# A change to a kernel

A Trainium2 kernel in raw Bass. Each change is traced through the code before it is run; then its result is given, and at the end why.

## The inputs

From the reference program:

~~~python
D_MODEL = 1024
BATCH = 1
SEQ = 128
DEPTH = 2
DEC_BATCH = 1
DEC_SEQ = 512
PAST_LEN = 256
GRID_W = 64
Q_BLOCK = 128
ROPE_THETA = 10000.0
EPS = 1e-6
N_MOD = 6
HEAD_DIM = 64
MIX_W = D_MODEL
MLA_HEADS = 6
MLA_NOPE = 32
MLA_ROPE = 32
MLA_V = 64
KV_RANK = 128
GQA_HEADS = 6
GQA_KV_HEADS = 2
GQA_GROUP = GQA_HEADS // GQA_KV_HEADS
DIFF_HEADS = 4
DIFF_QK = 32
DIFF_V = 64
MLA_W = MLA_HEADS * MLA_V
GQA_W = GQA_HEADS * HEAD_DIM
DIFF_W = DIFF_HEADS * DIFF_V
IN_SIZES = (MLA_HEADS * (MLA_NOPE + MLA_ROPE), KV_RANK, MLA_ROPE,
            GQA_HEADS * HEAD_DIM, GQA_KV_HEADS * HEAD_DIM, GQA_KV_HEADS * HEAD_DIM,
            DIFF_HEADS * 2 * DIFF_QK, DIFF_HEADS * 2 * DIFF_QK, DIFF_HEADS * DIFF_V)
IN_COLS = sum(IN_SIZES)
N_GROUPS = 4
EXPERTS_PER_GROUP = 4
N_EXPERTS = N_GROUPS * EXPERTS_PER_GROUP
TOP_K = 2
D_FF_EXPERT = 256
kernel_name = 'hybrid_diffusion_prefix_trunk_step'
~~~

The reference program's inputs, by name, type and shape:

~~~text
x_prompt: float32 [1, 128, 1024]
x_sample: float32 [1, 512, 1024]
c: float32 [1, 1024]
cache_mla_ckv: float32 [1, 2, 256, 128]
cache_mla_krope: float32 [1, 2, 256, 32]
cache_gqa_k: float32 [1, 2, 256, 2, 64]
cache_gqa_v: float32 [1, 2, 256, 2, 64]
cache_diff_k: float32 [1, 2, 256, 4, 2, 32]
cache_diff_v: float32 [1, 2, 256, 4, 64]
c_ctx: float32 [1024]
norm1_g: float32 [2, 1024]
norm2_g: float32 [2, 1024]
w_mod: float32 [2, 1024, 6144]
b_mod: float32 [2, 6144]
w_in: float32 [2, 1024, 1952]
mla_kv_norm_g: float32 [2, 128]
mla_w_uk: float32 [2, 128, 6, 32]
mla_w_uv: float32 [2, 128, 6, 64]
gqa_q_norm_g: float32 [2, 64]
gqa_k_norm_g: float32 [2, 64]
diff_lambda: float32 [2, 4, 32]
diff_norm_g: float32 [2, 64]
w_out: float32 [2, 1024, 1024]
moe_w_group: float32 [2, 1024, 4]
moe_b_group: float32 [2, 4]
moe_w_router: float32 [2, 1024, 16]
moe_b_router: float32 [2, 16]
moe_w_gate: float32 [2, 16, 1024, 256]
moe_w_up: float32 [2, 16, 1024, 256]
moe_w_down: float32 [2, 16, 256, 1024]
final_norm_g: float32 [1024]
~~~

## The kernel

This version passes the check below. Parts that the changes do not touch are left out, as marked.

~~~python
from contextlib import ExitStack, nullcontext
import numpy as np
import concourse.bass as bass
from concourse import mybir
F32 = mybir.dt.float32
I32 = mybir.dt.int32
ALU = mybir.AluOpType
ACT = mybir.ActivationFunctionType
AX = mybir.AxisListType
P = 128
D = 1024
KC = D // P
DEPTH = 2
T_CTX, T_LAT, PAST = 128, 512, 256
NT = (T_CTX + T_LAT) // P
EPS = 1e-6
GRID_W = 64
ROPE_THETA = 10000.0
RANK = 128
HM, HG, GKV, GJ, HD = 6, 6, 2, 3, 4
FF = 256
# ... lines 22 to 30 stand in the diff
KCOL = [0, 128, 768, 256, 384, 512, 640]
SEEN = [0, 1, 3, 4, 5, 6]
KEYS = NU * P
# ... lines 34 to 48 left out
    return 512 + 128 * (u - 6), 576 + 128 * (u - 6)
WO_COLS = [(0, 384), (384, 768), (768, 1024)]
# ... lines 51 to 66 stand in the diff
SLOT_AT = {u[:3]: u[3] for u in USES}
USE_BEFORE = [max((h for h in range(g) if USES[h][3] == u[3]), default=None) for g, u in enumerate(USES)]
USE_CUM = [16 * sum({"moe": 0, "out": 4}.get(v[0], 1) for v in USES[:g + 1] if v[3] == u[3])
           for g, u in enumerate(USES)]
def trunk(nc, a, o):
# ... lines 72 to 77 left out
    with ctx:
        def sb(name, cols, dt=F32):
            return ctx.enter_context(nc.sbuf_tensor(name, [P, cols], dt))
        def sem(name):
            return ctx.enter_context(nc.semaphore(name))
        x = sb("x", NT * D)
        hT_region = sb("hT_region", KC * NT * P)
        ring = sb("ring", RING * 4096)
        arena = sb("arena", 6 * KEYS + NU * 768 + NT * D)
        qT = sb("qT", 2 * D)
# ... lines 88 to 108 left out
        cond_e = sb("cond_e", KC * 2)
        silu_c = sb("silu_c", KC * 2)
# ... lines 111 to 134 stand in the diff
        slot = [ring[:, s * 4096:(s + 1) * 4096] for s in range(RING)]
        kT = arena[:, 0:6 * KEYS].rearrange("p (j n) -> p j n", j=6)
        V0 = 6 * KEYS
        V = arena[:, V0:V0 + NU * 768].rearrange("p (u n) -> p u n", u=NU)
        Q0 = V0 + NU * 768
# ... lines 140 to 150 stand in the diff
               for s in range(2)]
        y_in = [[v[:, 1024 * k:1024 * (k + 1)] for k in range(2)]
                for v in (hT_region[:, 0:2048], hT_region[:, 2048:4096], arena[:, V0 + 4 * 768:V0 + 4 * 768 + 2048],
                          arena[:, Q0 + D:Q0 + 3 * D], arena[:, Q0 + 3 * D:Q0 + 5 * D])]
# ... lines 155 to 170 left out
        hidT = [work[:, 1024 + 256 * s:1024 + 256 * (s + 1)].rearrange("p (c n) -> p c n", c=2)
                for s in range(2)]
        ss1, rs1 = small[:, 0:5], small[:, 5:10]
        ss9, rs9 = small[:, 10:19], small[:, 20:29]
        inv9 = small[:, 30:39]
        lam4 = small[:, 86:90]
        lam = small[:, 90:91]
# ... lines 178 to 183 stand in the diff
            if j < MOD_FIRST:
                r = 32 * (j // 2)
# ... lines 186 to 192 left out
        def mod_bank(j):
            return 2 + j % 2 if j < MOD_FIRST else 1 + 2 * (j % 2)
# ... lines 195 to 202 stand in the diff
        s_cond = sem("s_cond")
        s_modbias = sem("s_modbias")
# ... lines 205 to 214 left out
        s_hg = [[sem(f"s_hg{l}_{s}") for s in range(2)] for l in range(DEPTH)]
        s_yout = [[sem(f"s_yout{l}_{s}") for s in range(2)] for l in range(DEPTH)]
        s_yin = [sem(f"s_yin{t}") for t in range(NT)]
        s_fill = sem("s_fill")
# ... lines 219 to 224 left out
        mod_evac = sem("mod_evac")
# ... lines 226 to 241 left out
        qt_done = sem("qt_done")
# ... lines 243 to 261 left out
        wo_done = sem("wo_done")
# ... lines 263 to 277 left out
        r_rows = sem("r_rows")
        idx_ready = sem("idx_ready")
        experts_ready = sem("experts_ready")
        gt_done = [sem(f"gt_done{l}") for l in range(DEPTH)]
        gt_evac_d = [sem(f"gt_evac_d{l}") for l in range(DEPTH)]
        gt_evac_a = [sem(f"gt_evac_a{l}") for l in range(DEPTH)]
        gu_done = [sem(f"gu_done{l}") for l in range(DEPTH)]
        sig_done = [sem(f"sig_done{l}") for l in range(DEPTH)]
        hid_ready = [sem(f"hid_ready{l}") for l in range(DEPTH)]
        ht_done = [sem(f"ht_done{l}") for l in range(DEPTH)]
        ht_evac = [sem(f"ht_evac{l}") for l in range(DEPTH)]
        dn_done = [sem(f"dn_done{l}") for l in range(DEPTH)]
# ... lines 290 to 304 left out
        def key_norm_rows(pool, l, t, rsqrt):
            pool.wait_ge(ss9_ready, l * NT + t + 1)
            rsqrt(rs9, ss9, 9).then_inc(rs9_ready, 1)
            if t == 0:
# ... lines 309 to 311 left out
                for dst, src in (
# ... lines 313 to 318 left out
                    pool.dma_start(dst, src).then_inc(s_ctxout, 16)
        def y_copy_a(act, l, i):
            with if_used(act, i):
                act.wait_ge(dn_done[l], i + 1)
                y_buffer_free(act, l, i)
                act.activation(y_out[i % 2][:, 512:1024], ps[:, 6, :], ACT.Copy).then_inc(y_evac_a[l], 1)
        def y_buffer_free(eng, l, i):
            if i >= 2:
                eng.wait_ge(s_yout[l][i % 2], 16 * (i // 2))
# ... lines 328 to 334 stand in the diff
        def rt(n, base=work):
            v = base[:, RT[0]:RT[0] + n]
            RT[0] += n
            return v
        def v3(v, n):
            return v.rearrange("p (t n) -> p t n", n=n)
        def v4(v):
            return v.rearrange("p (t g e) -> p t g e", t=NT, g=NGRP)
        r_gm, r_gs, r_gex, r_gtop = rt(5), rt(20), rt(20), rt(5)
        r_t1, r_t2, r_t3, r_og = rt(20), rt(20), rt(5), rt(20)
# ... lines 345 to 354 stand in the diff
        @block.sync
        def _(sp):
            for k, src in enumerate((a["c_ctx"], a["c"][0])):
                sp.dma_start(cond[:, k * KC:(k + 1) * KC], src.rearrange("(p c) -> p c", c=KC)).then_inc(s_cond, 16)
            def slot_free(g):
                uk, ul, ui, _ = USES[USE_BEFORE[g]]
                if uk == "mod":
                    sp.wait_ge(mod_done, ul * N_MOD + ui + 1)
                elif uk == "in":
                    sp.wait_ge(z_done, ul * 4 * NT + 4 * (NT - 1) + ui + 1)
                    if ui == 3:
# ... lines 366 to 408 stand in the diff
                if kind == "in" and i < 2 and l >= 1:
                    sp.wait_ge(s_yin[i], l * 32)
                if USE_BEFORE[g] is not None:
                    slot_free(g)
                if kind == "out":
                    c0, c1 = WO_COLS[i]
                    wo, dst = a["w_out"][l], to[:, 0:KC * (c1 - c0)].rearrange("p (c n) -> p c n", c=KC)
                    for rows, p0, c_ in ((wo[0:384], 0, 0), (wo[384:576], 0, 3), (wo[576:768], 64, 3),
# ... lines 417 to 419 left out
                        sp.dma_start(dst[p0:p0 + np_, c_:c_ + nc_, :],
                                     rows.rearrange("(c p) n -> p c n", p=np_)[:, :, c0:c1]
                                     ).then_inc(w_landed[at], 16)
                    continue
                name, (c0, c1) = {"mod": ("w_mod", (i * 512, (i + 1) * 512)), "in": ("w_in", BLK[min(i, 3)])}[kind]
                sp.dma_start(to[:, 0:KC * (c1 - c0)].rearrange("p (c n) -> p c n", c=KC),
                             a[name][l].rearrange("(p c) n -> p c n", c=KC)[:, :, c0:c1]
                             ).then_inc(w_landed[at], 16)
        @block.gpsimd
        def _(pool):
            dma = pool.dma_start
            for v in (ident[:], wuk[:], sel64[:], k_tok[:]):
# ... lines 432 to 461 stand in the diff
            pool.memset(sel64[64:128, 1:2], 1.0 / 64)
            pool.drain()
            pool.sem_inc(c_const, 1)
            dma(x_t[0], a["x_prompt"][0]).then_inc(s_x0, 16)
            roots = [0]
            def rsqrt(out, v, n):
                pool.tensor_scalar(v, v, EPS, None, ALU.add).then_inc(eps_in, 1)
# ... lines 469 to 471 left out
            def mod_store(l, j):
                pool.wait_ge(mod_evac, l * N_MOD + j + 1)
# ... lines 474 to 515 left out
            dma(rope[:].rearrange("p (t n) -> p t n", t=NT),
                a["rope_table"].rearrange("(t p) n -> p t n", p=P)).then_inc(s_rope, 16)
            norm1_root(0, 0)
            pool.wait_ge(w_landed[0], 32)
# ... lines 520 to 525 stand in the diff
                for k in range(2):
                    dma(mod_rows[l, k], a["b_mod"][l]).then_inc(s_modbias, 16)
            for l in range(DEPTH):
# ... lines 529 to 545 left out
                def factors(t):
# ... lines 547 to 552 left out
                    pool.tensor_tensor(fac[:, 12:16], msv[:], rec1[:], ALU.mult).then_inc(fac_ready, 1)
# ... lines 554 to 557 left out
                def rows(dst, j):
                    for k in range(2):
                        dma(dst[:, k, :], row_b(mod_rows[l, k, j * D:(j + 1) * D], D)
                            ).then_inc(s_bcast, 16)
                for t in range(NT - 1):
                    squares(t)
# ... lines 564 to 571 stand in the diff
                dma(gate1l, row_b(mod_rows[l, 1, 2 * D:3 * D], D)).then_inc(s_gate1, 16)
                rows(b2b, 3)
# ... lines 574 to 576 left out
                dma(gate2c, row_b(mod_rows[l, 0, 5 * D:6 * D], D)).then_inc(s_gate2, 16)
                for t in range(NT):
# ... lines 579 to 581 left out
                    dma(h_rows[t * P:(t + 1) * P, :], h2).then_inc(s_hout, 16)
                pool.wait_ge(slots_ready, l + 1)
# ... lines 584 to 590 stand in the diff
                        pool.wait_ge(y_evac_a[l], i + 1)
                        dma(y_rows[i * P:(i + 1) * P, :], y_out[i % 2]).then_inc(s_yout[l][i % 2], 16)
                load_tiles_used(pool, l)
                for i in range(N_ET):
                    with if_used(pool, i):
                        if i < 2:
                            pool.wait_ge(wo_done, l * 15 + 15)
# ... lines 598 to 628 left out
            def y_leaves(t):
                pool.wait_ge(f_out, t + 1)
                dst = o["y_prompt"][0] if t == 0 else o["y_sample"][0, (t - 1) * P:t * P, :]
# ... lines 632 to 641 left out
        def _(act):
# ... lines 643 to 651 left out
            def norm1_sums(l, t):
# ... lines 653 to 660 left out
                act.activation(xn[t % 2], x_t[t], ACT.Square, scale=D ** -0.5,
                               accum_out=ss1[:, t:t + 1]).then_inc(ss1_ready, 1)
# ... lines 663 to 682 left out
            def final_sums(t):
                act.wait_ge(x_ready, (DEPTH - 1) * NT + t + 1)
                act.activation(work[:, 1024 * (t % 2):1024 * (t % 2 + 1)], x_t[t], ACT.Square, scale=D ** -0.5,
                               accum_out=ssf[:, t:t + 1]).then_inc(f_ss, 1)
                act.drain()
            for l in range(DEPTH):
# ... lines 689 to 735 left out
                def probs(k, m):
# ... lines 737 to 741 left out
                    act.activation(v, v, ACT.Exp, bias=negm[:, 2 * (k % 3) + m:2 * (k % 3) + m + 1], scale=-1.0,
                                   accum_out=sums[:, c:c + 1]).then_inc(exp_done, 1)
                def probsT(k, b):
                    t, p = divmod(k, N_PR)
                    u = UNIT_OF[p]
                    to = prT[u % 2]
# ... lines 748 to 780 left out
                def norm2_sums(t):
# ... lines 782 to 785 left out
                    act.activation(h2, x_t[t], ACT.Square, scale=D ** -0.5,
                                   accum_out=ss2[:, t:t + 1]).then_inc(ss2_ready, 1)
# ... lines 788 to 803 left out
                def rows_in(i):
                    with if_used(act, i):
                        act.wait_ge(gt_done[l], i + 1)
                        if i >= 2:
                            act.wait_ge(gu_done[l], i - 1)
                        act.activation(hgT[i % 2][:, 4:8, :], ps[:, 1, :].rearrange("p (c n) -> p c n", c=4),
                                       ACT.Copy).then_inc(gt_evac_a[l], 1)
# ... lines 811 to 844 left out
        def _(dve):
            tt, ts, stt, cp = dve.tensor_tensor, dve.tensor_scalar, dve.scalar_tensor_tensor, dve.tensor_copy
            red = dve.tensor_reduce
# ... lines 848 to 870 left out
            for l in range(DEPTH):
# ... lines 872 to 1019 left out
                def difference(k):
# ... lines 1021 to 1029 left out
                    to = p1
                    if p in (6, 8):
                        to = dbuf if t else dctx
# ... lines 1033 to 1078 left out
                def x_add(t, b):
                    c0, c1 = WO_COLS[b]
# ... lines 1081 to 1087 stand in the diff
                    tt(x_t[t][:, c0:c1], x_t[t][:, c0:c1], xo_tmp[:, 0:c1 - c0], ALU.add).then_inc(xo_done, 1)
                    dve.drain()
# ... lines 1090 to 1153 left out
                tt(r_d, r_m2, r_m1, ALU.subtract).then_inc(r_sub, 1)
                first_of(v3(r_es2, 4), r_m2, r_o2)
                for O_, o_ in ((r_O1, r_o1), (r_O2, r_o2)):
                    tt(v4(O_), v3(r_og, 4).unsqueeze(3).to_broadcast([P, NT, NGRP, EPG]),
# ... lines 1158 to 1168 stand in the diff
                dve.drain()
# ... lines 1170 to 1199 stand in the diff
                red(r_sl[:, 0:NT], v3(r_O1, NE), AX.X, ALU.add)
                red(r_sl[:, NT:2 * NT], v3(r_O2, NE), AX.X, ALU.add)
# ... lines 1202 to 1208 stand in the diff
                tt(tile_hot, by_tile(r_tl), tiles, ALU.is_ge)
                dve.drain()
                red(r_tl, tile_hot, AX.X, ALU.add)
# ... lines 1212 to 1217 left out
                tt(place_hot, r_sl.unsqueeze(2).to_broadcast([P, 2 * NT, P]),
                   lane[:].unsqueeze(1).to_broadcast([P, 2 * NT, P]), ALU.is_equal)
                tok = tok_id[:].unsqueeze(2).to_broadcast([P, NT, N_ET])
# ... lines 1221 to 1226 stand in the diff
                dve.drain()
                tt(r_den, r_den, r_gtop, ALU.mult)
                dve.drain()
# ... lines 1230 to 1237 stand in the diff
                        if i >= 2:
                            dve.wait_ge(gu_done[l], i - 1)
                        cp(hgT[i % 2][:, 0:4, :], ps[:, 0, :].rearrange("p (c n) -> p c n", c=4)).then_inc(gt_evac_d[l], 1)
# ... lines 1241 to 1253 left out
                def hiddenT(i):
                    with if_used(dve, i):
                        dve.wait_ge(ht_done[l], i + 1)
                        if i >= 2:
                            dve.wait_ge(dn_done[l], i - 1)
                        cp(hidT[i % 2], ps[:, 4, 0:FF].rearrange("p (c n) -> p c n", c=2)).then_inc(ht_evac[l], 1)
                def y_copy(i):
                    with if_used(dve, i):
                        dve.wait_ge(dn_done[l], i + 1)
                        y_buffer_free(dve, l, i)
                        cp(y_out[i % 2][:, 0:512], ps[:, 5, :]).then_inc(y_evac_d[l], 1)
                load_tiles_used(dve, l)
                rows_in(0)
# ... lines 1267 to 1276 stand in the diff
                    add_experts(l, t)
                    if l == DEPTH - 1 and t >= 2:
# ... lines 1279 to 1282 left out
        def _(pe):
            mm = pe.matmul
            def tr(out, in_):
                return pe.transpose(out, in_, ident[:])
            pe.sem_inc(k2_done, 1)
            pe.sem_inc(hT_evac, 1)
# ... lines 1289 to 1303 left out
            def mod_T(l):
# ... lines 1305 to 1307 left out
                for j in range(2):
                    if j == 1:
                        pe.wait_ge(modT_done, 2 * l + 1)
                    for c in range(KC):
                        at = 2 * (KC * j + c)
# ... lines 1313 to 1342 left out
            for l in range(DEPTH):
                w_slots = {}
                def landed(kind, i):
# ... lines 1346 to 1402 left out
                def scores(k):
                    t, p = divmod(k, N_PR)
                    block_, plane, rows, n, _ = pair_of(p)
# ... lines 1406 to 1582 left out
                last.then_inc(r_rows, 1)
                def rows_T(i):
                    with if_used(pe, i):
                        pe.wait_ge(s_hg[l][i % 2], 16 * (i // 2 + 1))
                        if i >= 1:
                            pe.wait_ge(gt_evac_d[l], i)
                            pe.wait_ge(gt_evac_a[l], i)
                        else:
                            pe.wait_ge(xo_done, l * 15 + 15)
                        for c in range(KC):
# ... lines 1593 to 1611 stand in the diff
                        if i >= 1:
                            pe.wait_ge(ht_evac[l], i)
                        for c in range(2):
                            last = tr(ps[:, 4, c * P:(c + 1) * P], hid[i % 2][:, c:FF:2])
# ... lines 1616 to 1639 stand in the diff
                        down(i - 1)
# ... lines 1641 to 1649 left out
def _rope_table():
# ... lines 1651 to 1654 left out
    row, col = (n // GRID_W).astype(np.float32), (n % GRID_W).astype(np.float32)
# ... lines 1656 to 1668 left out
def kernel(**inputs):
# ... lines 1670 to 1672 left out
    arrays, a, o = {}, {}, {}
# ... lines 1674 to 1679 stand in the diff
    for name, shape in _OUTS:
        o[name] = nc.dram_tensor(f"out_{name}", shape, F32, kind="ExternalOutput").ap()
# ... lines 1682 to 1684 left out
~~~

## The check

Each version is built for the chip and then run in the instruction-level simulator with its race detector on. The run must end, and the outputs must be finite and agree with the reference within bounds. A version can fail by a data race, a semaphore race, a deadlock, NaN or inf, wrong values, a read of memory that it has not written, or a refusal by the build. The simulator fills memory that was never written with NaN and refuses most reads of bytes that still belong to an earlier tile.

## Change 1, to the kernel above

~~~diff
--- before.py
+++ after.py
@@ -22,9 +22,13 @@
 NE, NGRP, EPG = 16, 4, 4
 BLK = [(0, 512), (512, 928), (928, 1440), (1440, 1952)]
 N_PAIR = 2 * NT * P
-N_ET = (N_PAIR + NE * (P - 1)) // P
+HALF = P // 2
+N_ET = ((N_PAIR + NE * HALF) // HALF - 1 + 1) // 2
+N_HALF = 2 * N_ET
+C_MAX = NT * P // HALF
 N_SLOT = N_ET * P
 MIN_ET = -(-N_PAIR // P)
+EI_SLOT, EI_NEW, EI_A, EI_FORM, EI_USED = N_HALF, 2 * N_HALF, 3 * N_HALF, 3 * N_HALF + N_ET, 4 * N_HALF
 N_SMALL_IN = 20
 N_SMALL_FIRST = 12
 NU = 2 + NT
@@ -51,16 +55,30 @@
 RING = 4
 N_MOD = 12
 MOD_FIRST = 4
+LATE = (3, 2, 0, 1)
+EVEN_SLOTS = (LATE[0], LATE[2])
+def step_tables():
+    at = [LATE[x % RING] for x in range(NE)] + [0]
+    a, form = [], []
+    for x in range(NE):
+        odd, even = (x, x + 1) if x % 2 else (x + 1, x)
+        a += [at[x], at[odd]]
+        form += [2, EVEN_SLOTS.index(LATE[even % RING])]
+    out = np.zeros((2, 2, NE), np.float32)
+    for k, g in enumerate((a, form)):
+        for x in range(NE - 1):
+            out[k, 1, x] = g[2 * x + 1] - g[2 * x]
+            out[k, 0, x] = g[2 * x + 2] - g[2 * x + 1]
+    return out
 def ring_uses():
-    late = (3, 2, 0, 1)
     uses = [("mod", 0, j, j) for j in range(MOD_FIRST)]
     for l in range(DEPTH):
         uses += [("in", l, b, b) for b in range(len(BLK))]
         uses += [("mod", l, j, (j - MOD_FIRST) % 3) for j in range(MOD_FIRST, N_MOD)]
         uses += [("out", l, b, (b + N_MOD - MOD_FIRST) % 3) for b in range(len(WO_COLS))]
         if l + 1 < DEPTH:
-            uses += [("mod", l + 1, j, late[j]) for j in range(MOD_FIRST)]
-        uses += [("moe", l, i, late[i % RING]) for i in range(N_ET)]
+            uses += [("mod", l + 1, j, LATE[j]) for j in range(MOD_FIRST)]
+        uses += [("moe", l, e, LATE[e]) for e in range(RING)]
     return uses
 USES = ring_uses()
 USE_AT = {u[:3]: g for g, u in enumerate(USES)}
@@ -111,24 +129,20 @@
         modrow = sb("modrow", 2 * 512)
         modcol = sb("modcol", 2 * 2 * KC)
         small = sb("small", 160)
-        negh = sb("negh", 16)
         sums = sb("sums", 2 * MAPS)
-        fac = sb("fac", 16)
         rec1 = sb("rec1", 4)
         msv = sb("msv", 4)
         negm = sb("negm", 6)
         coef = sb("coef", 2)
         desc = sb("desc", 4)
-        k128 = sb("k128", NT)
-        le = sb("le", NE * NE)
         lt = sb("lt", NT * NT)
-        iota_t = sb("iota_t", N_ET)
         rout_w = sb("rout_w", 2 * NT)
         tok_id = sb("tok_id", NT)
         lane = sb("lane", P)
+        lane_w = sb("lane_w", 64)
         slots_i = sb("slots_i", 2 * NT, I32)
         idx = sb("idx", N_ET, I32)
-        experts_i = sb("experts_i", N_ET + 1, I32)
+        experts_i = sb("experts_i", EI_USED + 1, I32)
         ps = ctx.enter_context(nc.psum_tensor("ps", [P, 8, 512], F32))
         x_t = [x[:, t * D:(t + 1) * D] for t in range(NT)]
         hT = hT_region[:].rearrange("p (c n) -> p c n", c=KC)
@@ -140,11 +154,11 @@
         q_tok = [arena[:, Q0 + t * D:Q0 + (t + 1) * D] for t in range(NT)]
         gate1c, gate1l = arena[:, 1024:2048], arena[:, 0:1024]
         b2b = arena[:, 2048:4096].rearrange("p (k n) -> p k n", k=2)
-        gate2c = arena[:, 4096:5120]
+        gate2c = qT[:, 0:D]
         gain_f = arena[:, 0:1024]
-        gain_b = q_tok[1]
+        gain_b = q_tok[4]
         a2b = arena[:, Q0 + 2 * D:Q0 + 4 * D].rearrange("p (k n) -> p k n", k=2)
-        w_dn = [arena[:, 9216 + 2048 * s:9216 + 2048 * (s + 1)] for s in range(2)]
+        DN0 = 4096
         y_out = [arena[:, 13312 + 1024 * s:13312 + 1024 * (s + 1)] for s in range(2)]
         hg = [hT_region[:, 1024 * s:1024 * (s + 1)] for s in range(2)]
         hgT = [hT_region[:, 2048 + 1024 * s:2048 + 1024 * (s + 1)].rearrange("p (c n) -> p c n", c=KC)
@@ -178,6 +192,12 @@
         neglam = small[:, 91:92]
         ss2, rs2 = small[:, 104:109], small[:, 109:114]
         ssf, rsf = small[:, 114:119], small[:, 119:124]
+        fac, negh = small[:, 39:55], small[:, 55:71]
+        slot_step = small[:, 124:140]
+        by_step = lane_w[:, 0:64].rearrange("p (k n) -> p k n", k=2)
+        k64 = small[:, 140:150]
+        iota_t = lane[:, 0:N_HALF]
+        two = lane[:, 0:N_HALF:2]
         k_view = [k_tok[:, 640 * s:640 * (s + 1)] for s in range(2)]
         gate2l = modrow[:, 0:D]
         def mod_rows_of(j):
@@ -195,8 +215,10 @@
         mod_c = modcol[:].rearrange("p (j k c) -> p j k c", j=2, k=2)
         silu_v = silu_c[:].rearrange("p (k c) -> p k c", k=2)
         w_landed = [sem(f"w_landed{s}") for s in range(RING)]
+        wgu_first = [sem(f"wgu_first{e}") for e in range(RING)]
+        wd_first = [sem(f"wd_first{e}") for e in range(RING)]
         wgu_landed = [[sem(f"wgu_landed{l}_{s}") for s in range(RING)] for l in range(DEPTH)]
-        wd_landed = [[sem(f"wd_landed{l}_{s}") for s in range(2)] for l in range(DEPTH)]
+        wd_landed = [[sem(f"wd_landed{l}_{s}") for s in range(RING)] for l in range(DEPTH)]
         s_setup_dma = sem("s_setup_dma")
         s_small = sem("s_small")
         s_vcache = sem("s_vcache")
@@ -328,7 +350,7 @@
         tiles_used = {}
         def load_tiles_used(eng, l):
             eng.wait_ge(experts_ready, l + 1)
-            tiles_used[eng] = eng.value_load(experts_i[0:1, N_ET:N_ET + 1], min_val=MIN_ET, max_val=N_ET)
+            tiles_used[eng] = eng.value_load(experts_i[0:1, EI_USED:EI_USED + 1], min_val=MIN_ET, max_val=N_ET)
         def if_used(eng, i):
             return eng.If(tiles_used[eng] > i) if i >= MIN_ET else nullcontext()
         RT = [0]
@@ -345,10 +367,13 @@
         r_sel, r_es, r_m1, r_m2, r_o1, r_o2 = rt(80), rt(20), rt(5), rt(5), rt(20), rt(20)
         r_es2, r_d, r_ex2, r_den = rt(20), rt(5), rt(5), rt(5)
         r_O1, r_O2, r_M = rt(80), rt(80), rt(80)
-        r_cn, r_rank, r_big, r_add = rt(80), rt(80), rt(400), rt(80)
+        r_cn, r_rank, r_big, r_add = rt(80), rt(80), rt(N_HALF * NE), rt(80)
         r_c, r_nt, r_incl, r_excl = rt(16), rt(16), rt(16), rt(16)
-        r_sl, r_tl, r_ex = rt(2 * NT), rt(2 * NT), rt(N_ET)
+        r_sl, r_tl, r_ex = rt(2 * NT), rt(2 * NT), rt(N_HALF)
+        r_at, r_one, r_two, r_used = rt(N_HALF), rt(N_HALF), rt(N_ET), rt(1)
+        r_par, r_lim, r_steps, r_le = rt(NE // 2), rt(NE), rt(2 * N_ET), rt(NE * NE)
         assert RT[0] <= 2048
+        r_wide = hT_region[:, 4352:4352 + N_HALF * NE]
         tile_hot = hT_region[:, 2048:2048 + 2 * NT * N_ET].rearrange("p (k i) -> p k i", i=N_ET)
         pair_tok = hT_region[:, 2560:2560 + 2 * NT * N_ET].rearrange("p (k i) -> p k i", i=N_ET)
         place_hot = hT_region[:, 3072:3072 + 2 * NT * P].rearrange("p (k n) -> p k n", n=P)
@@ -366,43 +391,59 @@
                         sp.wait_ge(pv_done, (ul + 1) * NUT)
                 elif uk == "out":
                     sp.wait_ge(wo_done, ul * 15 + 3 * (NT - 1) + ui + 1)
-                elif USES[g][0] == "moe":
-                    sp.wait_ge(gu_done[ul], ui + 1)
                 else:
-                    for tile in range(ui % RING, ui + 1, RING):
-                        if tile >= MIN_ET - RING:
-                            with if_used(sp, tile):
-                                sp.wait_ge(gu_done[ul], tile + 1)
-            def tile_expert(l, i):
-                return sp.snap(l * NE + sp.value_load(experts_i[0:1, i:i + 1], min_val=0, max_val=NE - 1))
-            def down_weights(l, i):
+                    for step in range(MIN_ET - 1, N_ET):
+                        with if_used(sp, step):
+                            sp.wait_ge(gu_done[ul], step + 1)
+            def gate_up_weights(l, e, to, landed):
+                dst = to.rearrange("p (c k n) -> p c k n", c=KC, k=2)
+                for k, name in enumerate(("moe_w_gate", "moe_w_up")):
+                    sp.dma_start(dst[:, :, k, :], a[name].rearrange("l e (p c) f -> (l e) p c f", c=KC)[e]
+                                 ).then_inc(landed, 16)
+            def down_weights(l, e, to, landed):
+                sp.dma_start(to.rearrange("p (c n) -> p c n", c=2),
+                             a["moe_w_down"].rearrange("l e (p c) n -> (l e) p c n", c=2)[e]).then_inc(landed, 16)
+            def first_of_expert(u):
+                return sp.If(sp.value_load(experts_i[0:1, EI_NEW + u:EI_NEW + u + 1], min_val=0, max_val=1) > 0)
+            def expert_and_slot(l, u):
+                e = sp.value_load(experts_i[0:1, u:u + 1], min_val=0, max_val=NE - 1)
+                at = sp.value_load(experts_i[0:1, EI_SLOT + u:EI_SLOT + u + 1], min_val=0, max_val=RING - 1)
+                return sp.snap(l * NE + e), at
+            def gate_up_of_step(l, i):
                 with if_used(sp, i):
-                    if i >= 2:
-                        sp.wait_ge(dn_done[l], i - 1)
-                    else:
-                        sp.wait_ge(wo_done, l * 15 + 15)
-                    sp.dma_start(w_dn[i % 2].rearrange("p (c n) -> p c n", c=2),
-                                 a["moe_w_down"].rearrange("l e (p c) n -> (l e) p c n", c=2)[tile_expert(l, i)]
-                                 ).then_inc(wd_landed[l][i % 2], 16)
+                    sp.wait_ge(gu_done[l], i - 1)
+                    for u in (2 * i, 2 * i + 1):
+                        with first_of_expert(u):
+                            e, at = expert_and_slot(l, u)
+                            gate_up_weights(l, e, ring[:, bass.ds(sp.snap(at * 4096), 4096)],
+                                            wgu_landed[l][u % RING])
+                        with sp.Else():
+                            sp.sem_inc(wgu_landed[l][u % RING], 32)
+            def down_of_step(l, i):
+                with if_used(sp, i):
+                    sp.wait_ge(dn_done[l], i - 1)
+                    for u in (2 * i, 2 * i + 1):
+                        with first_of_expert(u):
+                            e, at = expert_and_slot(l, u)
+                            down_weights(l, e, arena[:, bass.ds(sp.snap(at * 2048 + DN0), 2048)],
+                                         wd_landed[l][u % RING])
+                        with sp.Else():
+                            sp.sem_inc(wd_landed[l][u % RING], 16)
             for g, (kind, l, i, at) in enumerate(USES):
-                if kind == "moe" and i == 0:
-                    load_tiles_used(sp, l)
-                if kind == "moe" and i == 1:
-                    sp.wait_ge(s_hg[l][0], 16)
                 to = slot[at]
                 if kind == "moe":
-                    with if_used(sp, i):
-                        slot_free(g)
-                        dst = to.rearrange("p (c k n) -> p c k n", c=KC, k=2)
-                        e = tile_expert(l, i)
-                        for k, name in enumerate(("moe_w_gate", "moe_w_up")):
-                            sp.dma_start(dst[:, :, k, :],
-                                         a[name].rearrange("l e (p c) f -> (l e) p c f", c=KC)[e]
-                                         ).then_inc(wgu_landed[l][i % RING], 16)
-                    if i >= 1:
-                        down_weights(l, i - 1)
-                    if i == N_ET - 1:
-                        down_weights(l, i)
+                    slot_free(g)
+                    gate_up_weights(l, l * NE + i, to, wgu_first[i])
+                    if i == 0:
+                        sp.wait_ge(wo_done, l * 15 + 15)
+                    down_weights(l, l * NE + i, arena[:, DN0 + 2048 * at:DN0 + 2048 * (at + 1)], wd_first[i])
+                    if i == RING - 1:
+                        load_tiles_used(sp, l)
+                        for step in range(2, N_ET + 1):
+                            if step < N_ET:
+                                gate_up_of_step(l, step)
+                            if step > 2:
+                                down_of_step(l, step - 1)
                     continue
                 if kind == "in" and i == 0 and l == 0:
                     sp.wait_ge(w_landed[2], 16)
@@ -432,30 +473,29 @@
                 pool.memset(v, 0.0)
             pool.memset(tri[:], 1.0)
             pool.memset(ones[:], 1.0)
-            pool.memset(le[:], 1.0)
             pool.memset(lt[:], 1.0)
-            pool.memset(negh[:], -0.5)
+            pool.memset(negh, -0.5)
             pool.memset(inv9[:, 0:1], 1.0 / RANK)
             pool.memset(inv9[:, 1:9], 1.0 / 64)
             pool.iota(desc[:], pattern=[[-1, 4]], base=4, channel_multiplier=0,
                       allow_small_or_imprecise_dtypes=True)
-            pool.iota(k128[:], pattern=[[P, NT]], base=0, channel_multiplier=0,
+            pool.iota(k64, pattern=[[HALF, C_MAX]], base=0, channel_multiplier=0,
                       allow_small_or_imprecise_dtypes=True)
-            pool.iota(iota_t[:], pattern=[[1, N_ET]], base=0, channel_multiplier=0,
-                      allow_small_or_imprecise_dtypes=True)
+            for e in range(RING):
+                pool.memset(slot_step[:, e:NE:RING], float(LATE[(e + 1) % RING] - LATE[e]))
             pool.iota(tok_id[:], pattern=[[P, NT]], base=0, channel_multiplier=1,
                       allow_small_or_imprecise_dtypes=True)
             pool.iota(lane[:], pattern=[[1, P]], base=0, channel_multiplier=0,
                       allow_small_or_imprecise_dtypes=True)
             pool.drain()
+            pool.memset(k64[:, 0:1], -1.0)
+            pool.memset(slot_step[:, NE - 1:NE], 0.0)
             pool.affine_select(out=ident[:], in_=ident[:], compare_op=ALU.not_equal, fill=1.0, base=0,
                                pattern=[[-1, P]], channel_multiplier=1)
             pool.affine_select(out=tri[:], in_=tri[:], compare_op=ALU.is_gt, fill=0.0, base=0,
                                pattern=[[1, P]], channel_multiplier=-1)
             pool.affine_select(out=lt[:], in_=lt[:], compare_op=ALU.is_gt, fill=0.0, base=0,
                                pattern=[[1, NT], [-1, NT]], channel_multiplier=0)
-            pool.affine_select(out=le[:], in_=le[:], compare_op=ALU.is_ge, fill=0.0, base=0,
-                               pattern=[[1, NE], [-1, NE]], channel_multiplier=0)
             pool.drain()
             pool.memset(sel64[0:64, 0:1], 1.0 / 64)
             pool.drain()
@@ -520,6 +560,8 @@
             dma(x[:, D:].rearrange("p (t n) -> p t n", t=NT - 1),
                 a["x_sample"][0].rearrange("(t p) n -> p t n", p=P)).then_inc(s_setup_dma, 16)
             norm1_root(0, 1)
+            dma(by_step[0:1, :, :].rearrange("p k n -> p (k n)"),
+                a["step_tables"].rearrange("k m e -> (k m e)").unsqueeze(0)).then_inc(s_fill, 16)
             small_loads(0, N_SMALL_FIRST, N_SMALL_IN)
             value_loads(0)
             for l in range(DEPTH):
@@ -564,8 +606,10 @@
                     factors(t)
                     if t == 2:
                         pool.wait_ge(qt_done, l * 2 * NT + 8)
+                        rows(a2b, 4)
+                    if t == 3:
+                        pool.wait_ge(qt_done, l * 2 * NT + 10)
                         dma(gain_b, row_b(a["norm2_g"][l], D)).then_inc(s_bcast, 16)
-                        rows(a2b, 4)
                 pool.wait_ge(s_done, (l + 1) * NS)
                 pool.wait_ge(s_ctxout, l * 96 + 96)
                 dma(gate1c, row_b(mod_rows[l, 0, 2 * D:3 * D], D)).then_inc(s_gate1, 16)
@@ -584,7 +628,7 @@
                 pool.wait_ge(idx_ready, l + 1)
                 pool.wait_ge(s_hout, l * 80 + 80)
                 if l == 0:
-                    pool.wait_ge(s_fill, 16)
+                    pool.wait_ge(s_fill, 32)
                 def y_store(i):
                     with if_used(pool, i):
                         pool.wait_ge(y_evac_d[l], i + 1)
@@ -1081,7 +1125,7 @@
                     n = 3 * t + b
                     if n == 0:
                         dve.wait_ge(s_gate1, (l + 1) * 32)
-                        dve.wait_ge(s_fill, 16)
+                        dve.wait_ge(s_fill, 32)
                     dve.wait_ge(wo_done, l * 15 + n + 1)
                     tt(xo_tmp[:, 0:c1 - c0], ps[:, n % 4, 0:c1 - c0], (gate1l if t else gate1c)[:, c0:c1], ALU.mult)
                     dve.drain()
@@ -1158,11 +1202,13 @@
                        v3(o_, 4).unsqueeze(2).to_broadcast([P, NT, NGRP, EPG]), ALU.mult)
                 dve.drain()
                 tt(r_M, r_O1, r_O2, ALU.add).then_inc(r_mask, 1)
+                tt(r_le.rearrange("p (e s) -> p e s", e=NE), lane[:, 0:NE].unsqueeze(2).to_broadcast([P, NE, NE]),
+                   lane[:, 0:NE].unsqueeze(1).to_broadcast([P, NE, NE]), ALU.is_ge)
                 dve.wait_ge(r_count, l + 1)
                 cp(r_cn, ps[:, 6, 128:208])
                 cp(r_rank, ps[:, 6, 256:336])
                 dve.drain()
-                big4 = r_big.rearrange("p (t e s) -> p t e s", t=NT, e=NE)
+                big4 = r_big[:, 0:NT * NE * NT].rearrange("p (t e s) -> p t e s", t=NT, e=NE)
                 tt(big4, r_cn.rearrange("p (s e) -> p e s", e=NE).unsqueeze(1).to_broadcast([P, NT, NE, NT]),
                    v3(lt[:], NT).unsqueeze(2).to_broadcast([P, NT, NE, NT]), ALU.mult)
                 red(r_c, r_cn.rearrange("p (s e) -> p e s", e=NE), AX.X, ALU.add)
@@ -1170,30 +1216,43 @@
                 red(v3(r_add, NE), big4, AX.X, ALU.add)
                 dve.drain()
                 tt(r_rank, r_rank, r_add, ALU.add)
-                b3 = r_big[:, 0:NE * NT].rearrange("p (e s) -> p e s", e=NE)
-                tt(b3, r_c.unsqueeze(2).to_broadcast([P, NE, NT]),
-                   k128[:].unsqueeze(1).to_broadcast([P, NE, NT]), ALU.is_gt)
+                b3 = r_big[:, 0:NE * C_MAX].rearrange("p (e s) -> p e s", e=NE)
+                tt(b3, r_c.unsqueeze(2).to_broadcast([P, NE, C_MAX]),
+                   k64.unsqueeze(1).to_broadcast([P, NE, C_MAX]), ALU.is_gt)
                 dve.drain()
                 red(r_nt, b3, AX.X, ALU.add)
                 dve.drain()
                 b5 = r_big[:, 0:NE * NE].rearrange("p (e s) -> p e s", e=NE)
                 tt(b5, r_nt.unsqueeze(1).to_broadcast([P, NE, NE]),
-                   le[:].rearrange("p (e s) -> p e s", e=NE), ALU.mult)
+                   r_le.rearrange("p (e s) -> p e s", e=NE), ALU.mult)
                 dve.drain()
                 red(r_incl, b5, AX.X, ALU.add)
                 dve.drain()
-                b6 = r_big[0:1, 0:N_ET * NE].rearrange("p (i e) -> p i e", e=NE)
-                tt(b6, r_incl[0:1, :].unsqueeze(1).to_broadcast([1, N_ET, NE]),
-                   iota_t[0:1, :].unsqueeze(2).to_broadcast([1, N_ET, NE]), ALU.is_le)
                 tt(r_excl, r_incl, r_nt, ALU.subtract)
-                dve.drain()
-                red(r_ex[0:1, :], b6, AX.X, ALU.add)
-                stt(v3(r_rank, NE), r_excl.unsqueeze(1).to_broadcast([P, NT, NE]), float(P), v3(r_rank, NE),
-                    ALU.mult, ALU.add)
-                dve.drain()
-                cp(experts_i[0:1, N_ET:N_ET + 1], r_incl[0:1, NE - 1:NE])
-                dve.drain()
-                ts(experts_i[0:1, 0:N_ET], r_ex[0:1, :], float(NE - 1), None, ALU.min).then_inc(experts_ready, 1)
+                ts(r_par, r_incl[:, 0:NE:2], 0.5, None, ALU.mult)
+                dve.drain()
+                halves = lane[:, 0:N_ET + 1]
+                b7 = r_big[:, 0:NE // 2 * (N_ET + 1)].rearrange("p (e s) -> p e s", s=N_ET + 1)
+                tt(b7, r_par.unsqueeze(2).to_broadcast([P, NE // 2, N_ET + 1]),
+                   halves.unsqueeze(1).to_broadcast([P, NE // 2, N_ET + 1]), ALU.is_equal)
+                ts(r_lim[:, 0:NE:2], r_nt[:, 0:NE:2], float(HALF), -float(HALF), ALU.mult, ALU.add)
+                ts(r_lim[:, 1:NE:2], r_nt[:, 1:NE:2], 0.0, float(HALF), ALU.mult, ALU.add)
+                dve.drain()
+                red(r_par, b7, AX.X, ALU.add)
+                tt(v3(r_add, NE), v3(r_rank, NE), r_lim.unsqueeze(1).to_broadcast([P, NT, NE]), ALU.is_ge)
+                dve.drain()
+                ts(r_par, r_par, -float(HALF), float(HALF), ALU.mult, ALU.add)
+                dve.drain()
+                par2 = r_par.unsqueeze(1).unsqueeze(3).to_broadcast([P, NT, NE // 2, 2])
+                a4 = r_add.rearrange("p (t e k) -> p t e k", t=NT, k=2)
+                tt(a4, a4, par2, ALU.mult)
+                ts(r_excl, r_excl, float(HALF), None, ALU.mult)
+                dve.drain()
+                tt(r_excl[:, 1:NE:2], r_excl[:, 1:NE:2], r_par, ALU.subtract)
+                tt(r_rank, r_rank, r_add, ALU.add)
+                dve.drain()
+                tt(v3(r_rank, NE), v3(r_rank, NE), r_excl.unsqueeze(1).to_broadcast([P, NT, NE]), ALU.add)
+                dve.drain()
                 tt(r_O1, r_O1, r_rank, ALU.mult)
                 tt(r_O2, r_O2, r_rank, ALU.mult)
                 dve.drain()
@@ -1202,7 +1261,7 @@
                 dve.drain()
                 def by_tile(v):
                     return v.unsqueeze(2).to_broadcast([P, 2 * NT, N_ET])
-                tiles = iota_t[:].unsqueeze(1).to_broadcast([P, 2 * NT, N_ET])
+                tiles = iota_t[:, 0:N_ET].unsqueeze(1).to_broadcast([P, 2 * NT, N_ET])
                 cp(slots_i[:], r_sl).then_inc(slots_ready, 1)
                 ts(r_tl, r_sl, 1.0 / P, None, ALU.mult)
                 dve.drain()
@@ -1221,6 +1280,37 @@
                 for k in range(2):
                     last = tt(pair_tok[:, k * NT:(k + 1) * NT, :], tile_hot[:, k * NT:(k + 1) * NT, :], tok, ALU.mult)
                 last.then_inc(r_hot, 1)
+                b6 = r_big[0:1, :].rearrange("p (i e) -> p i e", e=NE)
+                row = slice(0, 1)
+                tt(b6, r_incl[row, :].unsqueeze(1).to_broadcast([1, N_HALF, NE]),
+                   iota_t[row, :].unsqueeze(2).to_broadcast([1, N_HALF, NE]), ALU.is_le)
+                ts(r_two[row, :], two[row, :], r_incl[row, NE - 1:NE], None, ALU.is_lt, ALU.add,
+                   accum_out=r_used[row, :])
+                dve.drain()
+                red(r_ex[row, :], b6, AX.X, ALU.add)
+                ts(experts_i[row, EI_USED:EI_USED + 1], r_used[row, :], 0.0, None, ALU.add)
+                b8 = r_big[row, :].rearrange("p (i n) -> p i n", n=2 * NE)
+                b9 = r_wide[row, :].rearrange("p (i n) -> p i n", n=2 * NE)
+                for k in range(2):
+                    dve.drain()
+                    tt(b9, b8, by_step[row, k, :].unsqueeze(1).to_broadcast([1, N_ET, 2 * NE]), ALU.mult)
+                    dve.drain()
+                    red(r_steps[row, k * N_ET:(k + 1) * N_ET], b9, AX.X, ALU.add)
+                dve.drain()
+                tt(b6, b6, slot_step[row, :].unsqueeze(1).to_broadcast([1, N_HALF, NE]), ALU.mult)
+                ts(r_ex[row, :], r_ex[row, :], float(NE - 1), None, ALU.min)
+                dve.drain()
+                red(r_at[row, :], b6, AX.X, ALU.add)
+                tt(r_one[row, 1:N_HALF], r_ex[row, 1:N_HALF], r_ex[row, 0:N_HALF - 1], ALU.subtract)
+                dve.drain()
+                ts(experts_i[row, EI_SLOT:EI_SLOT + N_HALF], r_at[row, :], float(LATE[0]), None, ALU.add)
+                cp(experts_i[row, 0:N_HALF], r_ex[row, :])
+                ts(experts_i[row, EI_A:EI_A + N_ET], r_steps[row, 0:N_ET], float(LATE[0]), None, ALU.add)
+                ts(experts_i[row, EI_FORM:EI_FORM + N_ET], r_steps[row, N_ET:2 * N_ET], 2.0, None, ALU.add)
+                stt(experts_i[row, EI_NEW + 1:EI_NEW + N_HALF], r_ex[row, 1:N_HALF], float(RING), r_one[row, 1:N_HALF],
+                    ALU.is_ge, ALU.mult).then_inc(experts_ready, 1)
+                dve.wait_ge(r_rows, l + 1)
+                cp(idx[:], ps[:, 6, 352:352 + N_ET]).then_inc(idx_ready, 1)
                 dve.wait_ge(r_exp, 2 * l + 2)
                 red(r_gtop, v3(r_gex, 4), AX.X, ALU.add)
                 ts(r_den, r_ex2, 1.0, None, ALU.add)
@@ -1230,8 +1320,6 @@
                 dve.reciprocal(rout_w[:, 0:NT], r_den)
                 dve.drain()
                 tt(rout_w[:, NT:2 * NT], rout_w[:, 0:NT], r_ex2, ALU.mult)
-                dve.wait_ge(r_rows, l + 1)
-                cp(idx[:], ps[:, 6, 352:352 + N_ET]).then_inc(idx_ready, 1)
                 def rows_in(i):
                     with if_used(dve, i):
                         dve.wait_ge(gt_done[l], i + 1)
@@ -1267,10 +1355,10 @@
                 for i in range(N_ET + 1):
                     if i >= 1:
                         hiddenT(i - 1)
+                    if i + 1 < N_ET:
+                        rows_in(i + 1)
                     if i < N_ET:
                         hidden(i)
-                    if i + 1 < N_ET:
-                        rows_in(i + 1)
                     if i >= 1:
                         y_copy(i - 1)
                 for t in range(2 if l + 1 < DEPTH else NT):
@@ -1593,19 +1681,33 @@
                             last = tr(ps[:, c // 4, (c % 4) * P:(c % 4 + 1) * P], hg[i % 2][:, c:D:KC])
                         last.then_inc(gt_done[l], 1)
                 def gate_up(i):
+                    form[i] = pe.value_load(experts_i[0:1, EI_FORM + i:EI_FORM + i + 1], min_val=0, max_val=2)
+                    a_at[i] = pe.value_load(experts_i[0:1, EI_A + i:EI_A + i + 1], min_val=0, max_val=RING - 1)
                     with if_used(pe, i):
-                        pe.wait_ge(wgu_landed[l][i % RING], 32 * (i // RING + 1))
-                        w = slot[SLOT_AT["moe", l, i]].rearrange("p (c n) -> p c n", c=KC)
-                        pe.wait_ge(gt_evac_d[l], i + 1)
-                        pe.wait_ge(gt_evac_a[l], i + 1)
-                        if i >= 2:
-                            pe.wait_ge(hid_ready[l], i - 1)
-                        elif l + 1 < DEPTH:
-                            pe.wait_ge(mod_evac, (l + 1) * N_MOD + MOD_FIRST)
-                        for c in range(KC):
-                            last = mm(ps[:, 2 + i % 2, :], hgT[i % 2][:, c, :], w[:, c, :],
-                                      start=(c == 0), stop=(c == KC - 1))
-                        last.then_inc(gu_done[l], 1)
+                        for u in (2 * i, 2 * i + 1):
+                            if u < RING:
+                                pe.wait_ge(wgu_first[u], 32 * (l + 1))
+                            else:
+                                pe.wait_ge(wgu_landed[l][u % RING], 32 * (u // RING))
+                        wa = ring[:, bass.ds(pe.snap(a_at[i] * 4096), 4096)].rearrange("p (c n) -> p c n", c=KC)
+                        g = ps[:, 2 + i % 2, :]
+                        h = hgT[i % 2]
+                        def of_two(b):
+                            wb = slot[b].rearrange("p (c n) -> p c n", c=KC)
+                            for c in range(KC):
+                                mm(g[0:HALF, :], h[:, c, 0:HALF], wa[:, c, :], start=(c == 0), stop=(c == KC - 1))
+                                last = mm(g[HALF:P, :], h[:, c, HALF:P], wb[:, c, :],
+                                          start=(c == 0), stop=(c == KC - 1))
+                            last.then_inc(gu_done[l], 1)
+                        with pe.If(form[i] > 1):
+                            for c in range(KC):
+                                last = mm(g, h[:, c, :], wa[:, c, :], start=(c == 0), stop=(c == KC - 1))
+                            last.then_inc(gu_done[l], 1)
+                        with pe.Else():
+                            with pe.If(form[i] > 0):
+                                of_two(EVEN_SLOTS[1])
+                            with pe.Else():
+                                of_two(EVEN_SLOTS[0])
                 def hidden_T(i):
                     with if_used(pe, i):
                         pe.wait_ge(hid_ready[l], i + 1)
@@ -1616,24 +1718,46 @@
                         last.then_inc(ht_done[l], 1)
                 def down(i):
                     with if_used(pe, i):
-                        pe.wait_ge(wd_landed[l][i % 2], 16 * (i // 2 + 1))
+                        for u in (2 * i, 2 * i + 1):
+                            if u < RING:
+                                pe.wait_ge(wd_first[u], 16 * (l + 1))
+                            else:
+                                pe.wait_ge(wd_landed[l][u % RING], 16 * (u // RING))
                         pe.wait_ge(ht_evac[l], i + 1)
                         if i >= 1:
                             pe.wait_ge(y_evac_d[l], i)
                             pe.wait_ge(y_evac_a[l], i)
-                        w = w_dn[i % 2].rearrange("p (c n) -> p c n", c=2)
-                        for k in range(2):
-                            for c in range(2):
-                                last = mm(ps[:, 5 + k, :], hidT[i % 2][:, c, :], w[:, c, k * 512:(k + 1) * 512],
-                                          start=(c == 0), stop=(c == 1))
-                        last.then_inc(dn_done[l], 1)
+                        wa = arena[:, bass.ds(pe.snap(a_at[i] * 2048 + DN0), 2048)].rearrange("p (c n) -> p c n", c=2)
+                        h = hidT[i % 2]
+                        def of_two(b):
+                            wb = arena[:, DN0 + 2048 * b:DN0 + 2048 * (b + 1)].rearrange("p (c n) -> p c n", c=2)
+                            for k in range(2):
+                                y = ps[:, 5 + k, :]
+                                for c in range(2):
+                                    cols = slice(k * 512, (k + 1) * 512)
+                                    mm(y[0:HALF, :], h[:, c, 0:HALF], wa[:, c, cols], start=(c == 0), stop=(c == 1))
+                                    last = mm(y[HALF:P, :], h[:, c, HALF:P], wb[:, c, cols],
+                                              start=(c == 0), stop=(c == 1))
+                            last.then_inc(dn_done[l], 1)
+                        with pe.If(form[i] > 1):
+                            for k in range(2):
+                                for c in range(2):
+                                    last = mm(ps[:, 5 + k, :], h[:, c, :], wa[:, c, k * 512:(k + 1) * 512],
+                                              start=(c == 0), stop=(c == 1))
+                            last.then_inc(dn_done[l], 1)
+                        with pe.Else():
+                            with pe.If(form[i] > 0):
+                                of_two(EVEN_SLOTS[1])
+                            with pe.Else():
+                                of_two(EVEN_SLOTS[0])
                 load_tiles_used(pe, l)
+                form, a_at = {}, {}
                 rows_T(0)
                 for i in range(N_ET + 1):
+                    if i < N_ET:
+                        gate_up(i)
                     if i >= 1:
                         hidden_T(i - 1)
-                    if i < N_ET:
-                        gate_up(i)
                     if i + 1 < N_ET:
                         rows_T(i + 1)
                     if i >= 1:
@@ -1674,6 +1798,7 @@
     given = {name: np.ascontiguousarray(inputs[name]) for name in _INS}
     given["rope_table"] = _rope_table()
     given["layer_consts"] = _layer_consts()
+    given["step_tables"] = step_tables()
     for name, v in given.items():
         arrays[f"in_{name}"] = v
         a[name] = nc.dram_tensor(f"in_{name}", v.shape, mybir.dt.from_np(v.dtype), kind="ExternalInput").ap()
~~~

### Trace

1. Hunks in order.
   - Constants: N_ET = (36 - 1 + 1)//2 = 18 and N_HALF = 36; C_MAX = 10; EI offsets 36, 72, 108, 126, 144.
   - Ring uses: four "moe" entries per layer in slots LATE = (3, 2, 0, 1).
   - Buffers: negh, fac, k64, slot_step move into `small`; iota_t becomes a view of lane; lane_w is new; gate2c goes to qT, gain_b to q_tok[4]; four w_dn slots start at DN0 = 4096.
   - Semaphores: wgu_first, wd_first, four wd_landed per layer.
   - Scratch: more `rt` columns, and r_wide in hT_region.
   - SP: preload of four experts, then conditional loads per half step.
   - Pool: setup changes, a second s_fill DMA, later gain_b load.
   - DVE: routing over halves of 64, step tables, idx copy moved earlier, rows_in(i+1) before hidden(i).
   - PE: gate_up and down with one or two experts; gate_up(i) before hidden_T(i-1).
   - Host: step_tables input.

2. Do the new scratch columns fit? The groups printed, in running total, come to 50, 115, 265, 300, 540 (O1, O2, M), 1356 (cn, rank, big 576, add), 1420, 1476, 1567 (at, one, two, used) and 1883 (par, lim, steps, le). `assert RT[0] <= 2048` holds. place_hot ends at 3072 + 1280 = 4352, where r_wide begins; it ends at 4928 of 5120 columns.

3. Is every experts_i word written before it is read? EI_SLOT, experts, EI_A, EI_FORM and EI_USED are full rows. EI_NEW is written from u = 1, and SP reads it first at u = 4. The last write carries `.then_inc(experts_ready, 1)`; it follows the other writes on the same VectorE queue, and load_tiles_used waits on that semaphore. The 64 numbers of by_step match (2, 2, 16), and DVE waits `s_fill, 32` in x_add before using them.

4. Half counts: k64 has its first entry set to -1, so every expert gets at least one half. The bound is 1280/64 + 16 = 36 halves, or 18 steps. Half u < 4 belongs to an expert no higher than u, so waiting on wgu_first[0..3] in steps 0 and 1 covers all four preloaded experts.

5. Can two increments of wgu_landed[l][0] mix? u = 4 (step 2) and u = 8 (step 4) share it. gate_up_of_step(4) begins with `sp.wait_ge(gu_done[l], 3)`, so step 2 has already passed its wait for 32. The Else branch adds 32 in place of two DMA increments of 16, so step 4's wait for 64 is met either way. The wd side has `dn_done[l], i - 1` doing the same with 16. No mixing there.

6. Ring slot reuse: a load for step i requires steps 0..i-2 done. Steps i-1 and i hold four halves, so at most four consecutive experts, on four distinct slots. An evicted expert e-4 is therefore already past. Down slots use 4096..12288; gate1 and b2b lie below 4096, a2b starts at 12800, y_out at 13312, and `wo_done, l * 15 + 15` guards the preload. gain_b left q_tok[1] for q_tok[4], above that span.

7. Deadlock from the new orders? In trip 1, PE runs gate_up(1), then hidden_T(0), which needs hid_ready 1 from DVE's hidden(0). DVE trip 0 does rows_in(1) first, needing gt_done 2 from rows_T(1), which PE issued in trip 0 after gate_up(0). rows_T(1) needs gt_evac 1 from rows_in(0). The chain has no cycle. In the last trip (i = 18) only hidden_T(17) and down(17) remain.

8. Half matmuls: `g[0:HALF, :]` and `g[HALF:P, :]` write partitions 0..63 and 64..127 of one bank, each with its own start. The Trainium skill's PSUM page says a first matmul clears bits only in the 32-partition quadrants it writes, so two groups in different quadrants of a bank do not disturb each other. K is 128 in both, so they share one row tile. Legal.

9. Now the waits of the removed gate_up body. Taken out are `pe.wait_ge(wgu_landed...)`, `pe.wait_ge(gt_evac_d[l], i + 1)`, `pe.wait_ge(gt_evac_a[l], i + 1)`, `pe.wait_ge(hid_ready[l], i - 1)` and, for i < 2 with a next layer, `pe.wait_ge(mod_evac, (l + 1) * N_MOD + MOD_FIRST)`. The added body waits only on wgu_first or wgu_landed.

10. hid_ready: gate_up(2) rewrites bank 2, last read by hidden(0). PE has run hidden_T(0) in trip 1, which waits `hid_ready[l], 1`. The new order supplies that one.

11. gt_evac: who orders the read of hgT? The matmuls read `h = hgT[i % 2]`. Chunks 0..3 are written by DVE's `cp(hgT[i % 2][:, 0:4, :], ps[:, 0, :]...)` and chunks 4..7 by ACT. Before trip 0 PE runs rows_T(0), incrementing gt_done to 1, then in trip 0 gate_up(0). rows_T(0) waits s_hg and xo_done only, and no gt_evac. DVE and ACT start their copies only when gt_done reaches 1, that is after PE's last transpose completes, while PE proceeds straight to the matmuls.

12. Could the weight waits stand in? wgu_first[0] and [1] rise on DMAs that SP issues after slot_free, which for layer 0 waits on mod_done of the next layer. Nothing there follows the copies. The value loads depend on experts_ready, earlier on DVE than rows_in(0). The next wait on gt_evac is rows_T(1)'s `gt_evac_d[l], 1`, after gate_up(0). A middle trip is the same: before gate_up(5), rows_T(5) has waited for gt_evac 5, while hgT[1] for i = 5 needs 6. Every trip's read is unordered with its writes.

13. What is in those bytes? hT_region 2048..3072 lately held tile_hot and pair_tok, so the stale contents are finite; no NaN is implied. Thus the fault shows as an unordered read and write, with wrong numbers behind it.

14. mod_evac: with a next layer, banks 2 and 3 also serve mod columns j < 4 through mod_bank. The evacuation's own lines are left out, so a second race there is possible but not needed.

15. Weighing: steps 11 and 12 give an SBUF race on hgT[0] in layer 0, step 0, on every schedule, since no semaphore path joins the copies to the matmuls. It comes before any output comparison. Forecast: the race detector reports PE's gate_up matmul against the DVE or ACT copy into hgT.

Verdict before the run: it fails with a data race (chance of passing: 3 in 100).

### Result

The version failed with a data race.

~~~text
RaceCondition: Single-core race (core 0)
WRITE(hT_region) without proper synchronization with prior op READ(hT_region) which is PE instruction #2152, but this WRITE is only synchronized with PE instructions through #2151.
Prior Instruction I-15808 :  PE Matmult out=[dt.float32@ps_set+1024:[[4096, 128], [1, 512]]] in=[dt.float32@ring_set:R[PE_tmp_15806][[16384, 128], [1, 512]], dt.float32@hT_region_set+2048:[[5120, 128], [1, 128]]] start_tensor_calc=True stop_tensor_calc=False tile_size=(128, 128) tile_position=(0, 0) 
Current Instruction I-10869 : DVE TensorCopy wait:S[gt_done0]>=1 out=[dt.float32@hT_region_set+2048:[[5120, 128], [1, 512]]] in=[dt.float32@ps_set:[[4096, 128], [1, 512]]]  update:S[gt_evac_d0]++1
~~~

## Trying a fix

Step 11 found this: I-15808, PE's gate-up read of `hT_region` at 2048, meets I-10869, DVE's copy waiting only on `gt_done0` for 1. A repair must supply both evacuation waits before the matmuls in `gate_up`; step 9's removed `mod_evac` wait, on banks 2 and 3, returns too.

~~~diff
--- before.py
+++ after.py
@@ -1690,4 +1690,8 @@
                             else:
                                 pe.wait_ge(wgu_landed[l][u % RING], 32 * (u // RING))
+                        pe.wait_ge(gt_evac_d[l], i + 1)
+                        pe.wait_ge(gt_evac_a[l], i + 1)
+                        if i < 2 and l + 1 < DEPTH:
+                            pe.wait_ge(mod_evac, (l + 1) * N_MOD + MOD_FIRST)
                         wa = ring[:, bass.ds(pe.snap(a_at[i] * 4096), 4096)].rearrange("p (c n) -> p c n", c=KC)
                         g = ps[:, 2 + i % 2, :]
~~~

Both halves of `hgT[i % 2]` are now complete before any form of the matmul reads them. `rows_T(i)` precedes `gate_up(i)`, and DVE's `rows_in(i)` comes before `hidden(i - 1)`, so the printed waits form no cycle. The `hid_ready` wait stays out because `hidden_T(i - 2)` already made it. The remaining risk is ACT's left-out order, or a fault in the conditional loads that the first race hid. Chance of passing: 88 in 100.

The patched version passed the check.

The run confirms the order on `hgT`; it was on the simulator, not on a chip. The patch cures the fault; PE gives up starting a gate-up before both copies end. Waits at the end of `rows_T(i)` would order the same read, but they would stand before `down(i - 2)` on PE. ACT's order is left out, and if its copy for step `i` comes after `y_copy_a` for step `i - 2`, that form would deadlock; no run tried it. Returning the `mod_evac` wait guesses at left-out evacuation lines: no run tested that hunk alone, so it may be more order than needed.

## Why change 1 failed

Each read of `hgT` by `gate_up` must be ordered after both of its evacuations, by a wait on PE or by a chain of waits that leads from them to PE; the rule rests on the code. Before the change, `gate_up` itself waited for `i + 1` on `gt_evac_d` and `gt_evac_a`, and that alone protected these lines. A chip is exposed too: the Trainium skill's architecture page says engines run in parallel and meet only at semaphores, so the matmul can read the old contents of `hgT`. Whether a given run goes wrong there depends on timing.

The trace in hindsight. The trace's forecast was right. Step 11 decided it, after step 9 had listed the removed waits; step 12 closed the weight waits and value loads as substitutes. Recounted: scratch 1883 of 2048, `r_wide` 4352 to 4928, 36 halves or 18 steps, waits 32 then 64 on the shared semaphore. Step 13's view of stale contents is partial: `tile_hot` and `pair_tok` take 180 columns each of the 1024, and the failing run stopped before any value was compared. Step 14's doubt rested on left-out evacuation lines and stays open, since the patched version has the `mod_evac` wait again and no run left it out with the `hgT` waits in place. The patched version passes without the removed `hid_ready` wait, which agrees with step 10.

To carry over. When a matmul body is rewritten for a new weight layout, list every wait of the old body by the operand it protected, and find for each a line in the new order that still waits, directly or through other waits, for that operand's writer or, where a bank is to be rewritten, for its last reader. A wait for the weights says nothing about the activations, unless a chain of waits leads to it from their writers.
